# A change to a kernel

A Trainium2 kernel in raw Bass. Each change is traced through the code before it is run; then its result is given, and at the end why.

## The inputs

From the reference program:

~~~python
D_MODEL = 1024
BATCH = 1
SEQ = 512
DEPTH = 2
DEC_BATCH = 8
DEC_SEQ = 1
PAST_LEN = 1024
PAGE_SIZE = 128
ROPE_THETA = 10000.0
LN_EPS = 1e-5
NEG_INF = -1e30
ALPHA = (2 * DEPTH) ** 0.25
BETA = (8 * DEPTH) ** -0.25
N_EVEN = (DEPTH + 1) // 2
N_ODD = DEPTH // 2
WINDOW = 128
SWA_HEADS = 8
SWA_KV_HEADS = 2
SWA_HEAD_DIM = 64
SWA_GROUP = SWA_HEADS // SWA_KV_HEADS
RET_HEADS = 8
RET_DK = 64
RET_DV = 64
RET_CHUNK = 128
SWA_Q_W = SWA_HEADS * SWA_HEAD_DIM
SWA_KV_W = SWA_KV_HEADS * SWA_HEAD_DIM
RET_QK_W = RET_HEADS * RET_DK
RET_V_W = RET_HEADS * RET_DV
EVEN_SPLITS = (SWA_Q_W, SWA_KV_W, SWA_KV_W, RET_QK_W, RET_QK_W, RET_V_W, RET_V_W)
EVEN_IN_W = SWA_Q_W + 2 * SWA_KV_W + 2 * RET_QK_W + 2 * RET_V_W
EVEN_OUT_W = SWA_Q_W + RET_V_W
MLA_HEADS = 8
MLA_Q_RANK = 256
MLA_KV_RANK = 128
MLA_NOPE = 64
MLA_ROPE = 32
MLA_V = 64
MLA_IN_W = MLA_Q_RANK + MLA_KV_RANK + MLA_ROPE
MLA_ROW_W = MLA_KV_RANK + MLA_ROPE
Q_BLOCK = 128
N_MEM = 256
MEM_HEADS = 4
MOE_TOP_K = 2
~~~

The reference program's inputs, by name, type and shape:

~~~text
x_prompt: float32 [1, 512, 1024]
x_sample: float32 [8, 1, 1024]
mem_prompt: float32 [1, 256, 1024]
cache_swa_k: float32 [1, 8, 128, 2, 64]
cache_swa_v: float32 [1, 8, 128, 2, 64]
state_ret: float32 [1, 8, 8, 64, 64]
cache_mla: float32 [1, 80, 128, 160]
page_table: int32 [8, 8]
cache_mem_k: float32 [2, 8, 256, 4, 64]
cache_mem_v: float32 [2, 8, 256, 4, 64]
w_in_even: float32 [1, 1024, 2816]
swa_sink: float32 [1, 8]
ret_gn_g: float32 [1, 512]
ret_gn_b: float32 [1, 512]
w_out_even: float32 [1, 1024, 1024]
w_in_odd: float32 [1, 1024, 416]
mla_q_norm: float32 [1, 256]
mla_kv_norm: float32 [1, 128]
w_uq: float32 [1, 256, 768]
w_uk: float32 [1, 128, 8, 64]
w_uv: float32 [1, 128, 8, 64]
w_out_odd: float32 [1, 512, 1024]
w_mem_q: float32 [2, 1024, 256]
w_mem_k: float32 [2, 1024, 256]
w_mem_v: float32 [2, 1024, 256]
w_mem_o: float32 [2, 256, 1024]
moe_w_group: float32 [2, 1024, 4]
moe_b_group: float32 [2, 4]
moe_w_router: float32 [2, 1024, 16]
moe_b_router: float32 [2, 16]
moe_w_in: float32 [2, 16, 1024, 512]
moe_w_out: float32 [2, 16, 256, 1024]
ln_g: float32 [2, 3, 1024]
ln_b: float32 [2, 3, 1024]
~~~

## The kernel

This version passes the check below. Parts that the changes do not touch are left out, as marked.

~~~python
from contextlib import ExitStack
import numpy as np
import concourse.bass as bass
# ... lines 4 to 9 stand in the diff
P = 128
D = 1024
KD = D // P
SEQ = 512
DB = 8
T = SEQ + DB
HALF = T // 2
NT = 5
ROWS = [128, 128, 128, 128, 8]
PAST = 1024
DEPTH = 2
ALPHA = (2 * DEPTH) ** 0.25
EPS = 1e-5
NEG = -1e30
NE = 16
DE = 256
# ... lines 26 to 33 stand in the diff
def shape_constants():
    f = np.float32
# ... lines 36 to 58 left out
    qdec = np.exp((i[None, None, :] + 1) * lg[hp][:, :, None])
    kdec = np.exp((P - 1 - i)[:, None] * lg[None, :]) * 0.125
    sdec = np.exp(P * lg[hp])
    sdec1 = np.exp(lg[hp])
    bh = np.arange(64) // 8
# ... lines 64 to 70 stand in the diff
    small[:64, 16:24] = newmask
# ... lines 72 to 88 stand in the diff
        out.append((second, i))
# ... lines 90 to 95 stand in the diff
    jobs += [("xT", -1, t) for t in range(NT)]
    jobs += [("memT", m) for m in range(2)]
# ... lines 98 to 110 left out
    for l in range(DEPTH):
# ... lines 112 to 132 left out
        for g in range(4):
            jobs += [("kcT", l, g)] + ([("msS", l, g - 1)] if g else [])
# ... lines 135 to 142 stand in the diff
def decoder_step(nc, io, outs):
    (y_prompt, y_sample, swa_k_p, swa_v_p, ret_p, mla_p, mem_k_p, mem_v_p,
     swa_k_s, swa_v_s, ret_s, mla_s) = outs
    JOBS = psum_jobs()
    J = {key: n for n, key in enumerate(JOBS)}
    assert len(J) == len(JOBS)
    W = []
    def piece(name, src, shape, last):
        W.append((name, src, shape, last))
# ... lines 152 to 156 left out
    for i, last in enumerate(ein_last):
# ... lines 158 to 162 left out
    for l in range(DEPTH):
# ... lines 164 to 175 left out
                piece(("out", l, i), io["w_out_odd"][0, 256 * i:256 * i + 256].rearrange("(k p) n -> p k n", p=P),
                      (2, 1024), ("y", 3, 4))
# ... lines 178 to 189 stand in the diff
        def sem(name):
            return ctx.enter_context(nc.semaphore(name))
        PS = ctx.enter_context(nc.psum_tensor("PS", [P, 4, 1024], F32))
        ring = sb("ring", [P, SLOTS, PIECE])
        x = sb("x", [P, NT, D])
        xT = sb("xT", [P, KD, T])
        oT = xT
        ident = sb("ident", [P, P])
        cosf = sb("cosf", [P, T])
        sinf = sb("sinf", [P, T])
        rope_t = sb("rope_t", [P, NT, 64])
# ... lines 201 to 207 stand in the diff
        wr = sb("wr", [P, DEPTH, KD, 20])
        rb = sb("rb", [P, DEPTH, 20])
        ptab = sb("ptab", [1, 64], I32)
        pbuf = sb("pbuf", [P, 2, 1024])
        pT = sb("pT", [P, 2, 1024])
# ... lines 213 to 223 left out
        arena = sb("arena", [P, ARENA])
        at = [0]
        def part(*dims, at0=None):
            n = int(np.prod(dims))
            o = at[0] if at0 is None else at0
            if at0 is None:
                at[0] += n
                assert at[0] <= ARENA, at[0]
            v = arena[:, o:o + n]
            names = "abcde"[:len(dims)]
            if len(dims) > 1:
                v = v.rearrange("p (" + " ".join(names) + ") -> p " + " ".join(names),
                                **{c: d for c, d in zip(names, dims)})
            return v
# ... lines 238 to 249 left out
        S = part(4, 64)
# ... lines 251 to 265 left out
        at[0] = 0
# ... lines 267 to 270 left out
        sTm = part(2, 32)
# ... lines 272 to 292 stand in the diff
        cqT = part(2, T)
# ... lines 294 to 319 left out
        names = ["x_loaded", "mem_loaded", "const_in", "ident_in", "router_in", "sink_in", "gn_in", "cache_in",
                 "state_in", "newk_in", "kc_in", "vc_in", "odd_in", "ptab_in", "pages_in", "ln_in", "stored",
# ... lines 322 to 332 stand in the diff
        def full(eng, key):
            n = J[key]
            eng.wait_ge(pair_full[n % 4], n // 4 + 1)
        def free(ins, key):
            ins.then_inc(pair_free[J[key] % 4], 1)
        def taken(eng, key):
            n = J[key]
# ... lines 340 to 353 stand in the diff
        ATT += [("mem0", i, b) for i, b in enumerate(MEM_BLOCKS)]
# ... lines 355 to 365 left out
        def _(sp):
            def load(dst, src, signal):
                sp.dma_start(dst, src).then_inc(s[signal], 16)
            for t in range(NT):
                src = io["x_prompt"][0, t * P:t * P + P] if t < 4 else io["x_sample"].rearrange("b s d -> (b s) d")
                load(x[0:ROWS[t], t, :], src, "x_loaded")
            load(ident[:, :], io["c_ident"], "ident_in")
            load(arena[:, 2048:4096].rearrange("p (a b) -> p a b", a=2),
# ... lines 374 to 385 stand in the diff
                        for pg in range(NPAGE):
                            i = b * NPAGE + pg
                            r = sp.value_load(ptab[0:1, i:i + 1], min_val=0, max_val=79)
                            page = io["cache_mla"][0, bass.ds(r, 1)].rearrange("o p r -> p (o r)")
# ... lines 390 to 395 stand in the diff
            def load(dst, src, signal):
                pool.dma_start(dst, src).then_inc(s[signal], 16)
            def store(dst, src):
                pool.dma_start(dst, src).then_inc(s["stored"], 16)
# ... lines 400 to 404 left out
            def power(v):
                n_rstd[0] += 1
# ... lines 407 to 417 stand in the diff
                    pool.tensor_tensor(x[0:r, t, :], x[0:r, t, :], lnb[0:r, 0, :], ALU.mult).then_inc(s["pool_step"], 1)
# ... lines 419 to 424 stand in the diff
            load(decay[:, :, :], io["c_decay"], "const_in")
# ... lines 426 to 430 left out
            for l in range(DEPTH):
                load(wr[:, l, :, 0:4], io["moe_w_group"][l].rearrange("(k p) n -> p k n", p=P), "router_in")
# ... lines 433 to 438 stand in the diff
                    taken(pool, ("mkv", l, m))
# ... lines 440 to 466 left out
            for n in range(1, 4):
                if n > 1:
                    full(pool, ("retO", n - 1))
# ... lines 470 to 475 stand in the diff
                    full(pool, ("sU", j - 1))
                pool.tensor_tensor(vmk[0:8, :, :], v_tok[0:8, 4, 128 + j * P:256 + j * P].unsqueeze(1).to_broadcast([8, 8, P]),
                                   small[0:8, 24:32].unsqueeze(2).to_broadcast([8, 8, P]), ALU.mult).then_inc(s["vm_ready"], 1)
# ... lines 479 to 488 left out
            for l in range(DEPTH):
                if l == 1:
# ... lines 491 to 493 left out
                    for t in range(NT):
                        power(rms[0:ROWS[t], t % 2, 2:4])
                        pool.wait_ge(s["oin_ready"], t + 1)
                        dst = mla_p[0, 0, t * P:t * P + P] if t < 4 else mla_s[0].rearrange("b s r -> (b s) r")
# ... lines 498 to 502 left out
                pool.wait_ge(s["x_ready"], NT * (3 * l + 1))
                load_ln(3 * l + 1)
                for b in range(DB):
                    for dst, name, sg in ((Kc, "cache_mem_k", "kc_in"), (Vc, "cache_mem_v", "vc_in")):
                        load(dst[:, b, :, :], io[name][l, b].rearrange("(c p) h d -> p c (h d)", p=P), sg)
# ... lines 508 to 513 stand in the diff
                    pool.nop().then_inc(s["moe_done"], 1)
            for t in range(NT):
                dst = y_prompt[0, t * P:t * P + P] if t < 4 else y_sample.rearrange("b s d -> (b s) d")
# ... lines 517 to 519 left out
        def _(pe):
            def open_(key):
                n = J[key]
                if n >= 4:
                    pe.wait_ge(pair_free[n % 4], n // 4)
                return PS[:, n % 4, :]
            def close(mm, key):
                mm.then_inc(pair_full[J[key] % 4], 1)
            def transpose_x(i):
                for t in range(NT):
# ... lines 530 to 532 left out
                    pe.wait_ge(s["x_loaded"], 16 * NT) if i < 0 else pe.wait_ge(s["x_ready"], NT * i + t + 1)
# ... lines 534 to 550 left out
                def step_t(i):
                    key = att_key(kind, "T", i)
                    o = open_(key)
                    g, w = blocks[i][2:]
                    pe.wait_ge(s["probs_ready"], base + i + 1)
                    b = pbuf[:, (base + i) % 2, :].rearrange("p (g w) -> p g w", g=g)
                    for c in range(w // P):
                        for h in range(g):
                            col = (c * g + h) * P
                            mm = pe.transpose(o[:, col:col + P], b[:, h, c * P:c * P + P], ident[:, :])
                    close(mm, key)
# ... lines 562 to 861 left out
            def experts(l):
# ... lines 863 to 866 left out
                for t in range(NT):
                    for k in range(KD):
# ... lines 869 to 911 stand in the diff
                o = open_(key)
# ... lines 913 to 916 left out
                def oin_back(t):
# ... lines 918 to 920 left out
                    pe.wait_ge(s["oin_ready"], t + 1)
# ... lines 922 to 1077 left out
        def _(act):
            def copy(dst, src):
                return act.activation(dst, src, ACT.Copy)
            def take(key, dst, src):
                full(act, key)
                free(copy(dst, src(pair(key)) if callable(src) else src), key)
# ... lines 1084 to 1086 left out
                    take(("xT", i, t), xT[:, :, tile_cols(t)], lambda o: o[:, 0:KD * r].rearrange("p (k q) -> p k q", k=KD))
# ... lines 1088 to 1132 left out
                def exps(i):
                    n = base + i
                    g = blocks[i][2]
                    act.wait_ge(s["negmax_ready"], n + 1)
                    if kind == "swa":
                        act.activation(sinke[:, n % 2, :], sinke[:, n % 2, :], ACT.Exp)
                    for h in range(g):
                        ins = act.activation(prob_view(kind, i)[:, h, :], score_view(kind, i)[:, h, :], ACT.Exp,
                                             bias=negmax[:, n % 2, h:h + 1], scale=SCALE[kind],
                                             accum_out=rowsum[:, n % 2, h:h + 1])
                    free(ins, att_key(kind, "S", i))
# ... lines 1144 to 1186 left out
            def cross_attention(l):
# ... lines 1188 to 1190 left out
                def take_scores(g):
                    key = ("msS", l, g)
                    full(act, key)
                    for q in range(2):
                        dst = sTm[:, :, 8 * g:8 * g + 8].rearrange("p c (b x q) -> p q c b x", b=2, q=2)[:, q]
                        ins = copy(dst, pair(key)[:, 512 * q:512 * q + 8].rearrange("p (c b x) -> p c b x", c=2, b=2))
# ... lines 1197 to 1202 left out
                row_exps(sRm, 32, 256, 0.125, False)
# ... lines 1204 to 1230 stand in the diff
                def back(t):
# ... lines 1232 to 1239 left out
                for t in range(NT):
# ... lines 1241 to 1243 left out
                    if t:
                        act.wait_ge(s["sq_done"], t)
                    act.activation(scratch[0:r, 0:256], pair(key)[0:r, 0:256], ACT.Square, accum_out=rms[0:r, t % 2, 0:1])
                    act.activation(scratch[0:r, 256:384], pair(key)[0:r, 256:384], ACT.Square,
                                   accum_out=rms[0:r, t % 2, 1:2]).then_inc(s["sq_done"], 1)
# ... lines 1249 to 1294 left out
        def _(dve):
            steps = [0]
            def link(ins):
                ins.then_inc(s["vec_step"], 1)
                steps[0] += 1
                dve.wait_ge(s["vec_step"], steps[0])
# ... lines 1301 to 1409 left out
            def gated(n):
# ... lines 1411 to 1436 left out
                dve.tensor_tensor(flat, flat, g_s[0:r, n, :], ALU.mult).then_inc(s["gated_ready"], 1)
# ... lines 1438 to 1456 left out
            def norm(i):
                def stats(t):
                    r = ROWS[t]
                    xt = x[0:r, t, :]
                    if i:
                        dve.wait_ge(s["x_ready"], NT * (i - 1) + t + 1)
                    else:
                        dve.wait_ge(s["x_loaded"], 16 * NT)
                    if i % 3 < 2:
                        key = ("y", i, t)
                        full(dve, key)
# ... lines 1468 to 1475 stand in the diff
                    return variance(dve.tensor_scalar(rstd[0:r, t % 2, 0:1], mv_t[0:r, t % 2, 1:2], EPS, None, ALU.add))
                def normalise(t, n):
                    r = ROWS[t]
                    xt = x[0:r, t, :]
# ... lines 1480 to 1483 left out
                for t in range(NT):
                    more = stats(t + 1) if t + 1 < NT else None
# ... lines 1486 to 1494 left out
            def router(l):
# ... lines 1496 to 1503 left out
                wide = lambda i: rs[:, i, :].unsqueeze(2).to_broadcast([P, NT, 4])
                link(dve.tensor_reduce(rs[:, 0, :], gl, AX.X, ALU.max))
                first_max(oh, rs[:, 0, :], gl, rB)
                dve.tensor_tensor(rA, gl, wide(0), ALU.subtract).then_inc(s["router_neg"], 1)
# ... lines 1508 to 1513 left out
                link(dve.scalar_tensor_tensor(el4, oh1, NEG, el4, ALU.mult, ALU.add))
# ... lines 1515 to 1559 stand in the diff
                for t in range(NT):
# ... lines 1561 to 1567 left out
                    dve.wait_ge(s["sq_done"], t + 1)
                    dve.tensor_scalar(m[:, 2:3], m[:, 0:1], 1.0 / 256, EPS, ALU.mult, ALU.add)
                    dve.wait_ge(s["rstd_ready"], variance(dve.tensor_scalar(m[:, 3:4], m[:, 1:2], 1.0 / 128, EPS, ALU.mult, ALU.add)))
# ... lines 1571 to 1577 left out
                    dve.tensor_copy(kr4[0:r, t % 2, :].rearrange("p (a b) -> p a b", a=4),
                                    kr.unsqueeze(1).to_broadcast([r, 4, 32])).then_inc(s["oin_ready"], 1)
                def rotate(t):
# ... lines 1581 to 1583 left out
                    if t:
                        dve.wait_ge(s["qrtok_ready"], t)
# ... lines 1586 to 1594 left out
                        dve.tensor_tensor(q, q, u, ALU.add).then_inc(s["qrtok_ready"], 1)
# ... lines 1596 to 1599 left out
                def take(key, dst, src):
                    full(dve, key)
                    free(dve.tensor_copy(dst, src), key)
# ... lines 1603 to 1633 left out
def kernel(**inputs):
# ... lines 1635 to 1639 left out
    arrays, io = {}, {}
# ... lines 1641 to 1650 left out
    for name, a in given.items():
        arrays[f"in_{name}_dram"] = a
        io[name] = nc.dram_tensor(f"in_{name}_dram", a.shape, _mybir.dt.from_np(a.dtype), kind="ExternalInput").ap()
# ... lines 1654 to 1658 left out
~~~

## The check

Each version is built for the chip and then run in the instruction-level simulator with its race detector on. The run must end, and the outputs must be finite and agree with the reference within bounds. A version can fail by a data race, a semaphore race, a deadlock, NaN or inf, wrong values, a read of memory that it has not written, or a refusal by the build. The simulator fills memory that was never written with NaN and refuses most reads of bytes that still belong to an earlier tile. The race detector takes semaphore waits and drains, with what follows from them, as order. Queue order serves between TensorE's matmuls and transposes, except in the row-tile case below; on another engine it does not order a compute instruction's write after an earlier compute instruction's read, whatever the distance. It also counts as data races, when nothing orders them, two engines on one PSUM bank and 32-partition quadrant, reads included; two matmuls from different row tiles of one tiling mode into one bank and quadrant; and two Pool instructions in which different Q7 cores both read or both write the same 16 partitions, the cores being counted from each operand's start partition. A wait on an engine's compute instruction covers its earlier compute instructions. Most reads of SBUF or PSUM bytes last written under another tensor's name are refused, padding included.

## Change 1, to the kernel above

~~~diff
--- before.py
+++ after.py
@@ -4,6 +4,7 @@
 from concourse import mybir
 F32 = mybir.dt.float32
 I32 = mybir.dt.int32
+U32 = mybir.dt.uint32
 ALU = mybir.AluOpType
 ACT = mybir.ActivationFunctionType
 AX = mybir.AxisListType
@@ -26,8 +27,13 @@
 NPAGE = 8
 ROW_W = 160
 SLOTS = 5
-ARENA = 21600
+ARENA = 21500
 PIECE = 2048
+EXTRA_SLOTS = 4
+CAP = 96
+SPILL = 2 * T // (CAP + 1)
+NB = NE + SPILL
+STEPS = (T - 1) // CAP
 EIN_W = 2816
 def tile_cols(t):
     return slice(t * P, t * P + ROWS[t])
@@ -64,7 +70,7 @@
     newmask = np.where(bh[:, None] == np.arange(8)[None, :], 0.0, NEG)
     vmask = np.eye(8)
     iota4 = np.tile(np.arange(4) - 8.0, (P, 1))
-    small = np.zeros((P, 64), f)
+    small = np.zeros((P, 96), f)
     small[:, 0:8] = kdec
     small[:, 8:12] = sdec
     small[:, 12:16] = sdec1
@@ -72,17 +78,25 @@
     small[:8, 24:32] = vmask
     small[:, 32:36] = iota4
     small[:, 36:44] = -0.5
+    small[:, 44:60] = np.arange(16)
+    small[:, 60:60 + STEPS] = CAP * np.arange(1, STEPS + 1)
+    route = np.zeros((P, 4, P), f)
+    route[:, 0] = i[:, None] < i[None, :]
+    route[:, 1] = 1.0
+    before = np.arange(NE)[None, :] < np.arange(NE)[:, None]
+    route[:, 2:4] = before.reshape(1, 2, P)
+    tokens = np.arange(P, dtype=np.int32)[:, None] + P * np.arange(NT, dtype=np.int32)[None, :]
     return {
         "c_ident": np.eye(P, dtype=f),
         "c_cos": cos_f.astype(f), "c_sin": sin_f.astype(f),
         "c_rope": np.ascontiguousarray(rope_t, f),
         "c_band": band,
         "c_decay": np.ascontiguousarray(decay.astype(f)[:, by_bank]), "c_qdec": qdec.astype(f), "c_small": small,
+        "c_route": route, "c_tokens": tokens.astype(np.uint32), "c_no_tokens": np.zeros((CAP, NB), np.uint32), "c_no_row": np.zeros((1, 1, D), f),
     }
 SWA_BLOCKS = [(n, 4 * kv, 4, 128 if n == 0 else 256) for n in range(4) for kv in range(2)]
 MEM_BLOCKS = [(n, 0, 4, 256) for n in range(4)]
 MLA_BLOCKS = [(n, h, 2, 128 * (n + 1)) for n in range(4) for h in range(0, 8, 2)]
-MOE_BLOCKS = [(e, t) for e in range(NE) for t in range(NT)]
 def pipelined(first, second, third, n):
     out = [(first, 0)] + ([(first, 1)] if n > 1 else [])
     for i in range(n):
@@ -90,6 +104,13 @@
         if i + 2 < n:
             out.append((first, i + 2))
         out.append((third, i))
+    return out
+def expert_order():
+    out = [("X", 0), ("X", 1), ("H", 0)]
+    for e in range(NE):
+        out += [("X", e + 2)] if e + 2 < NE else []
+        out += [("H", e + 1)] if e + 1 < NE else []
+        out += [("Y", e)]
     return out
 def psum_jobs():
     jobs = []
@@ -135,8 +156,8 @@
         jobs += [("msS", l, 3), ("msR", l), ("msT", l), ("msO", l)]
         jobs += [("y", 3 * l + 1, t) for t in range(NT)]
         jobs += [("xT", 3 * l + 1, t) for t in range(NT)]
-        jobs += [("rt", l)]
-        jobs += [("moe" + s, l, i) for s, i in pipelined("H", "T", "Y", len(MOE_BLOCKS))]
+        jobs += [("rt", l), ("rank", l)]
+        jobs += [("moe" + s, l, e) for s, e in expert_order()]
         if l == 0:
             jobs += [("xT", 2, t) for t in range(NT)]
     return jobs
@@ -178,12 +199,21 @@
         piece(("mq", l), io["w_mem_q"][l].rearrange("(k p) n -> p k n", p=P), (8, 256), ("mq", l, 1))
         piece(("mo", l), io["w_mem_o"][l].rearrange("(k p) n -> p k n", p=P), (2, 1024), ("y", 3 * l + 1, 4))
         for e in range(NE):
-            last = NT * e + NT - 1
             for i in range(2):
                 piece(("wi", l, e, i), io["moe_w_in"][l, e, 512 * i:512 * i + 512].rearrange("(k p) n -> p k n", p=P),
-                      (4, 512), ("moeH", l, last))
-            piece(("wo", l, e), io["moe_w_out"][l, e].rearrange("(k p) n -> p k n", p=P), (2, 1024), ("moeY", l, last))
+                      (4, 512), ("moeH", l, e))
+            piece(("wo", l, e), io["moe_w_out"][l, e].rearrange("(k p) n -> p k n", p=P), (2, 1024), ("moeY", l, e))
     WI = {w[0]: n for n, w in enumerate(W)}
+    PLACE, held = [], {}
+    for n, (name, src, shape, last) in enumerate(W):
+        slots = range(SLOTS + EXTRA_SLOTS if name[0] in ("wi", "wo") else SLOTS)
+        slot = min(slots, key=lambda q: J[W[held[q][-1]][3]] if q in held else -1)
+        before = held.setdefault(slot, [])
+        PLACE.append((slot, len(before), before[-1] if before else None))
+        before.append(n)
+    x_rows = nc.dram_tensor("x_rows", (T, D), F32, kind="Internal").ap()
+    slot_tokens = nc.dram_tensor("slot_tokens", (CAP * NB, 1), U32, kind="Internal").ap()
+    y_rows = nc.dram_tensor("y_rows", (CAP * NB, D), F32, kind="Internal").ap()
     with ExitStack() as ctx:
         def sb(name, shape, dt=F32):
             return ctx.enter_context(nc.sbuf_tensor(name, shape, dt))
@@ -201,7 +231,12 @@
         band = sb("band", [P, 256])
         decay = sb("decay", [P, 8, P])
         qdec = sb("qdec", [P, 4, P])
-        small = sb("small", [P, 64])
+        small = sb("small", [P, 96])
+        route = qdec
+        tokens = sb("tokens", [P, NT], U32)
+        places = sb("places", [P, 2, NT], U32)
+        block_tokens = sb("block_tokens", [CAP, NB], U32)
+        spill = sb("spill", [1, 1 + SPILL], I32)
         lnb = sb("lnb", [P, 2, D])
         mkT = sb("mkT", [P, DEPTH, 2, 256])
         mv = sb("mv", [P, DEPTH, 2, 256])
@@ -272,21 +307,30 @@
         sRm = part(256)
         pTm = part(2, 32)
         at[0] = 0
-        acc = part(NT, D)
-        ex = part(2, 256)
-        actb = part(2, 256)
-        aTb = part(2, 2, P)
+        xs = part(3, D)
+        xsT = part(2, KD, CAP)
+        ex = part(2, 2, CAP)
+        actT = part(2, 2, CAP)
+        ybuf = part(2, D)
         L = part(NT, 20)
         rA = part(NT, 4)
         rB = part(NT, 4)
-        rC = part(NT, 4)
         oh = part(NT, 4)
         oh1 = part(NT, 4)
         oh2 = part(NT, 4)
         el4 = part(NT, 4)
         prod = part(NT, 16)
-        gates = part(NT, 16)
         rs = part(12, NT)
+        picks = part(2, NT, NE)
+        picked = part(NT, NE)
+        sel = part(2, NT, NE)
+        more = part(NE, STEPS)
+        pre = part(NE, NE)
+        pl = part(6, 2, NT)
+        per_e = part(3, NE)
+        sp_f = part(1 + SPILL)
+        assert at[0] <= ARENA - EXTRA_SLOTS * PIECE
+        y_of = (pbuf, pT)
         at[0] = 0
         cqn = part(2, 256)
         kr4 = part(2, P)
@@ -322,11 +366,16 @@
                  "mk_stored", "var_ready", "rstd_ready", "x_ready", "ln_norm", "swapped", "rope_done", "negmax_ready", "probs_ready",
                  "vec_step", "act_step", "pool_step", "g_exp", "qd_ready", "vm_ready", "gated_ready",
                  "row_neg", "row_exp", "row_probs", "router_neg", "router_exp", "moe_exp",
-                 "moe_done", "sq_done", "qrS_zero", "oin_ready", "qrtok_ready"]
+                 "moe_done", "picks_ready", "places_ready", "route_in", "tokens_in", "table_out", "scattered",
+                 "block_tokens_in", "x_out", "y_scaled", "combined", "sq_done", "qrS_zero", "oin_ready", "qrtok_ready"]
         s = {n: sem(n) for n in names}
         pair_full = [sem(f"pair_full{i}") for i in range(4)]
         pair_free = [sem(f"pair_free{i}") for i in range(4)]
-        slot_landed = [sem(f"slot_landed{i}") for i in range(SLOTS)]
+        slot_landed = [sem(f"slot_landed{i}") for i in range(SLOTS + EXTRA_SLOTS)]
+        xs_in = [sem(f"xs_in{i}") for i in range(3)]
+        y_out = [sem(f"y_out{i}") for i in range(2)]
+        y_in = [sem(f"y_in{i}") for i in range(2)]
+        spill_s = [{n: sem(f"spill{l}_{n}") for n in ("weights_in", "xs_in", "pe", "act", "dve", "y_out")} for l in range(DEPTH)]
         n_stored = [0]
         def pair(key):
             return PS[:, J[key] % 4, :]
@@ -340,14 +389,22 @@
             eng.wait_ge(pair_free[n % 4], n // 4 + 1)
         def wview(name):
             n = WI[name]
-            shape = W[n][2]
-            v = ring[:, n % SLOTS, 0:int(np.prod(shape))]
+            shape, slot = W[n][2], PLACE[n][0]
+            size = int(np.prod(shape))
+            at_ = ARENA - (SLOTS + EXTRA_SLOTS - slot) * PIECE
+            v = ring[:, slot, 0:size] if slot < SLOTS else arena[:, at_:at_ + size]
             if len(shape) == 2:
                 v = v.rearrange("p (a b) -> p a b", a=shape[0])
             return v
         def landed(eng, name):
             n = WI[name]
-            eng.wait_ge(slot_landed[n % SLOTS], 16 * (n // SLOTS + 1))
+            eng.wait_ge(slot_landed[PLACE[n][0]], 16 * (PLACE[n][1] + 1))
+        def uses(n, bufs, l, i):
+            return l * len(range(i % bufs, n, bufs)) + i // bufs + 1
+        def spilled(eng, l):
+            eng.wait_ge(s["places_ready"], l + 1)
+            count = eng.value_load(spill[0:1, 0:1], min_val=0, max_val=SPILL)
+            return eng.If(count > 0)
         def bank_pos(h):
             return 2 * (h % 2) + h // 2
         ATT = [("swa", i, b) for i, b in enumerate(SWA_BLOCKS)]
@@ -374,12 +431,32 @@
                  io["mem_prompt"][0].rearrange("(m p) d -> p m d", p=P), "mem_loaded")
             def load_piece(n):
                 name, src, shape, last = W[n]
-                if n >= SLOTS:
-                    full(sp, W[n - SLOTS][3])
-                sp.dma_start(wview(name), src).then_inc(slot_landed[n % SLOTS], 16)
+                slot, use, before = PLACE[n]
+                if before is not None:
+                    full(sp, W[before][3])
+                if slot >= SLOTS:
+                    sp.wait_ge(s["x_ready"], NT * 3 * name[1] + 1)
+                sp.dma_start(wview(name), src).then_inc(slot_landed[slot], 16)
+            def spilled_weights(l, n):
+                sem_ = spill_s[l]
+                with spilled(sp, l):
+                    for slot in range(3):
+                        full(sp, W[max(m for m in range(n) if PLACE[m][0] == slot)][3])
+                    for j in range(SPILL):
+                        if j:
+                            sp.wait_ge(sem_["pe"], 3 * j)
+                        e = sp.value_load(spill[0:1, 1 + j:2 + j], min_val=0, max_val=NE - 1)
+                        sp.dma_start(ring[:, 0:2, :].rearrange("p a (k n) -> p (a k) n", n=512),
+                                     io["moe_w_in"][l, bass.ds(e, 1)].rearrange("o (k p) n -> p (o k) n", p=P)
+                                     ).then_inc(sem_["weights_in"], 16)
+                        sp.dma_start(ring[:, 2, :].rearrange("p (k n) -> p k n", k=2),
+                                     io["moe_w_out"][l, bass.ds(e, 1)].rearrange("o (k p) n -> p (o k) n", p=P)
+                                     ).then_inc(sem_["weights_in"], 16)
+                    sp.wait_ge(sem_["pe"], 3 * SPILL)
             pages_before = WI[("uk",)]
             for n in range(len(W)):
                 if n == pages_before:
+                    spilled_weights(0, n)
                     sp.wait_ge(s["ptab_in"], 16)
                     sp.wait_ge(s["moe_done"], 1)
                     for b in range(DB):
@@ -390,6 +467,7 @@
                             sp.dma_start(nat[:, i, :], page[:, 0:P]).then_inc(s["pages_in"], 16)
                             sp.dma_start(natr[:, 32 * i:32 * i + 32], page[:, P:ROW_W]).then_inc(s["pages_in"], 16)
                 load_piece(n)
+            spilled_weights(1, len(W))
         @block.gpsimd
         def _(pool):
             step = [0]
@@ -407,11 +485,16 @@
                 pool.wait_ge(s["var_ready"], n_rstd[0])
                 pool.tensor_tensor(v, v, small[0:v.shape[0], 36:36 + v.shape[1]], ALU.pow).then_inc(s["rstd_ready"], 1)
             def norm_gains(i):
+                if i % 3 == 2:
+                    for t in range(2):
+                        outputs_in(i // 3, t)
                 pool.wait_ge(s["ln_in"], 32 * (i + 1))
                 power(rstd[0:ROWS[0], 0, 0:1])
                 for t in range(NT):
                     if t + 1 < NT:
                         power(rstd[0:ROWS[t + 1], (t + 1) % 2, 0:1])
+                    if i % 3 == 2 and t + 2 < NT:
+                        outputs_in(i // 3, t + 2)
                     n = NT * i + t
                     r = ROWS[t]
                     pool.wait_ge(s["ln_norm"], n + 1)
@@ -419,6 +502,45 @@
                     step[0] += 1
                     pool.wait_ge(s["pool_step"], step[0])
                     pool.tensor_tensor(x[0:r, t, :], x[0:r, t, :], lnb[0:r, 1, :], ALU.add).then_inc(s["x_ready"], 1)
+            def outputs_in(l, t):
+                if t >= 2:
+                    pool.wait_ge(s["combined"], NT * l + t - 1)
+                r = ROWS[t]
+                for c in range(2):
+                    pool.indirect_dma_start(y_of[c][0:r, t % 2, :], None, y_rows[:, :],
+                                            bass.IndirectOffsetOnAxis(ap=places[0:r, c, t:t + 1], axis=0)).then_inc(y_in[t % 2], 16)
+            def dispatch(l):
+                for t in range(NT):
+                    pool.dma_start(x_rows[t * P:t * P + ROWS[t], :], x[0:ROWS[t], t, :]).then_inc(s["x_out"], 16)
+                pool.wait_ge(s["tokens_in"], 16)
+                pool.wait_ge(s["table_out"], 32)
+                pool.wait_ge(s["places_ready"], l + 1)
+                for t in range(NT):
+                    r = ROWS[t]
+                    for c in range(2):
+                        pool.indirect_dma_start(slot_tokens[:, :], bass.IndirectOffsetOnAxis(ap=places[0:r, c, t:t + 1], axis=0),
+                                                tokens[0:r, t:t + 1], None).then_inc(s["scattered"], 16)
+                pool.wait_ge(s["scattered"], 16 * 2 * NT * (l + 1))
+                load(block_tokens[:, :], slot_tokens.rearrange("(s b) o -> s (b o)", b=NB), "block_tokens_in")
+                pool.wait_ge(s["block_tokens_in"], 16 * (l + 1))
+                pool.wait_ge(s["x_out"], 16 * NT * (l + 1))
+                def rows_in(buf, b, signal):
+                    pool.indirect_dma_start(xs[0:CAP, buf, :], None, x_rows[:, :],
+                                            bass.IndirectOffsetOnAxis(ap=block_tokens[:, b:b + 1], axis=0)).then_inc(signal, 16)
+                for e in range(NE):
+                    if e >= 3:
+                        full(pool, ("moeX", l, e - 3))
+                    rows_in(e % 3, e, xs_in[e % 3])
+                sem_ = spill_s[l]
+                with spilled(pool, l):
+                    full(pool, ("moeX", l, NE - 1))
+                    for j in range(SPILL):
+                        if j:
+                            pool.wait_ge(sem_["pe"], 3 * j)
+                        rows_in(0, NE + j, sem_["xs_in"])
+                    pool.wait_ge(sem_["y_out"], 16 * SPILL)
+                for i in range(2):
+                    pool.wait_ge(y_out[i], 16 * NE // 2 * (l + 1))
             load(cosf[:, :], io["c_cos"], "const_in")
             load(sinf[:, :], io["c_sin"], "const_in")
             load(band[:, :], io["c_band"], "const_in")
@@ -433,6 +555,10 @@
                 load(wr[:, l, :, 4:20], io["moe_w_router"][l].rearrange("(k p) n -> p k n", p=P), "router_in")
                 load(rb[:, l, 0:4], io["moe_b_group"][l].partition_broadcast(P), "router_in")
                 load(rb[:, l, 4:20], io["moe_b_router"][l].partition_broadcast(P), "router_in")
+            load(tokens[:, :], io["c_tokens"], "tokens_in")
+            pool.dma_start(slot_tokens.rearrange("(s b) o -> s (b o)", b=NB), io["c_no_tokens"]).then_inc(s["table_out"], 16)
+            pool.dma_start(y_rows.rearrange("(s b) d -> s b d", b=NB)[:, NE:, :], io["c_no_row"].to_broadcast([CAP, SPILL, D])
+                           ).then_inc(s["table_out"], 16)
             load(ptab[:, :], io["page_table"].rearrange("(o b) g -> o (b g)", o=1), "ptab_in")
             for l in range(DEPTH):
                 for m in range(2):
@@ -470,6 +596,8 @@
                 pool.tensor_tensor(qd, qrT[:, :, tile_cols(n)], qdec[:, :, :], ALU.mult).then_inc(s["qd_ready"], 1)
                 power(st[:, 16:24])
             power(st[:, 16:24])
+            pool.wait_ge(s["qd_ready"], 3)
+            load(route[:, :, :], io["c_route"], "route_in")
             full(pool, ("retO", 3))
             for j in range(4):
                 if j:
@@ -508,6 +636,7 @@
                 norm_gains(3 * l + 1)
                 pool.wait_ge(s["x_ready"], NT * (3 * l + 2))
                 load_ln(3 * l + 2)
+                dispatch(l)
                 norm_gains(3 * l + 2)
                 pool.wait_ge(s["x_ready"], NT * (3 * l + 3))
                 if l == 0:
@@ -869,43 +998,71 @@
                         mm = pe.matmul(o[0:ROWS[t], t * 32:t * 32 + 20], xT[:, k, tile_cols(t)], wr[:, l, k, :],
                                        start=(k == 0), stop=(k == KD - 1))
                 close(mm, key)
-                base = l * len(MOE_BLOCKS)
-                def step_h(i):
-                    e, t = MOE_BLOCKS[i]
-                    key = ("moeH", l, i)
+                key = ("rank", l)
+                o = open_(key)
+                pe.wait_ge(s["route_in"], 16)
+                pe.wait_ge(s["picks_ready"], l + 1)
+                for t in range(NT + 1):
+                    for u in range(min(t + 1, NT)):
+                        r = ROWS[u]
+                        mm = pe.matmul(o[:, 16 * t:16 * t + 16], route[0:r, 0 if u == t else 1, :], picked[0:r, u, :],
+                                       start=(u == 0), stop=(u == min(t, NT - 1)))
+                close(mm, key)
+                def rows_to_features(o, src):
+                    for k in range(KD):
+                        col = 512 * (k // 4) + CAP * (k % 4)
+                        mm = pe.transpose(o[:, col:col + CAP], src[0:CAP, k * P:k * P + P], ident[0:CAP, 0:CAP])
+                    return mm
+                def hidden(o, w, xT_):
+                    for c in range(4):
+                        col = 512 * (c // 2) + CAP * (c % 2)
+                        for k in range(KD):
+                            mm = pe.matmul(o[:, col:col + CAP], w(k)[:, c * P:c * P + P], xT_[:, k, :], start=(k == 0), stop=(k == KD - 1))
+                    return mm
+                def output(o, w, a):
+                    for h in range(2):
+                        for c in range(2):
+                            mm = pe.matmul(o[0:CAP, 512 * h:512 * h + 512], a[:, c, :], w[:, c, 512 * h:512 * h + 512],
+                                           start=(c == 0), stop=(c == 1))
+                    return mm
+                def step_x(e):
+                    key = ("moeX", l, e)
                     o = open_(key)
+                    pe.wait_ge(xs_in[e % 3], 16 * uses(NE, 3, l, e))
+                    close(rows_to_features(o, xs[:, e % 3, :]), key)
+                def step_h(e):
+                    key = ("moeH", l, e)
+                    o = open_(key)
+                    taken(pe, ("moeX", l, e))
                     for c in range(2):
                         landed(pe, ("wi", l, e, c))
-                        w = wview(("wi", l, e, c))
-                        for k in range(4):
-                            mm = pe.matmul(o[0:ROWS[t], 0:512], xT[:, 4 * c + k, tile_cols(t)], w[:, k, :],
-                                           start=(c == 0 and k == 0), stop=(c == 1 and k == 3))
-                    close(mm, key)
-                def step_t(i):
-                    e, t = MOE_BLOCKS[i]
-                    r = ROWS[t]
-                    key = ("moeT", l, i)
-                    o = open_(key)
-                    taken(pe, ("moeH", l, i))
-                    for c in range(2):
-                        mm = pe.transpose(o[:, c * P:c * P + r], actb[0:r, i % 2, c * P:c * P + P], ident[0:r, 0:r])
-                    close(mm, key)
-                def step_y(i):
-                    e, t = MOE_BLOCKS[i]
-                    r = ROWS[t]
-                    key = ("moeY", l, i)
+                    w = [wview(("wi", l, e, c)) for c in range(2)]
+                    close(hidden(o, lambda k: w[k // 4][:, k % 4, :], xsT[:, e % 2, :, :]), key)
+                def step_y(e):
+                    key = ("moeY", l, e)
                     o = open_(key)
                     landed(pe, ("wo", l, e))
-                    w = wview(("wo", l, e))
-                    taken(pe, ("moeT", l, i))
-                    for h in range(2):
-                        for c in range(2):
-                            mm = pe.matmul(o[0:r, 512 * h:512 * h + 512], aTb[:, i % 2, c, 0:r], w[:, c, 512 * h:512 * h + 512],
-                                           start=(c == 0), stop=(c == 1))
-                    close(mm, key)
-                steps = {"H": step_h, "T": step_t, "Y": step_y}
-                for st_, i in pipelined("H", "T", "Y", len(MOE_BLOCKS)):
-                    steps[st_](i)
+                    taken(pe, ("moeH", l, e))
+                    close(output(o, wview(("wo", l, e)), actT[:, e % 2, :, :]), key)
+                steps = {"X": step_x, "H": step_h, "Y": step_y}
+                for st_, e in expert_order():
+                    steps[st_](e)
+                sem_ = spill_s[l]
+                with spilled(pe, l):
+                    for e in range(NE - 3, NE):
+                        taken(pe, ("moeY", l, e))
+                    taken(pe, ("moeH", l, NE - 1))
+                    win = ring[:, 0:2, :].rearrange("p a (k n) -> p (a k) n", n=512)
+                    for j in range(SPILL):
+                        pe.wait_ge(sem_["xs_in"], 16 * (j + 1))
+                        rows_to_features(PS[:, 0, :], xs[:, 0, :]).then_inc(sem_["pe"], 1)
+                        pe.wait_ge(sem_["act"], 3 * j + 1)
+                        pe.wait_ge(sem_["weights_in"], 32 * (j + 1))
+                        hidden(PS[:, 1, :], lambda k: win[:, k, :], xsT[:, 0, :, :]).then_inc(sem_["pe"], 1)
+                        pe.wait_ge(sem_["dve"], 4 * (j + 1))
+                        if j:
+                            pe.wait_ge(sem_["act"], 3 * j)
+                        output(PS[:, 2, :], ring[:, 2, :].rearrange("p (k n) -> p k n", k=2), actT[:, 0, :, :]).then_inc(sem_["pe"], 1)
             def latent_attention():
                 taken(pe, ("xT", 2, 4))
                 key = ("ukT",)
@@ -1204,27 +1361,56 @@
                 take(("msT", l), pTm, lambda o: o[:, 0:64].rearrange("p (c r) -> p c r", c=2))
                 take(("msO", l), oT[:, 0:2, 512:520], lambda o: o[:, 0:16].rearrange("p (c b) -> p c b", c=2))
             def experts(l):
-                base = l * len(MOE_BLOCKS)
                 for n in range(2):
                     act.wait_ge(s["router_neg"], 2 * l + n + 1)
                     v = (rA, rs[:, 5:6, :])[n]
                     act.activation(v, v, ACT.Exp).then_inc(s["router_exp"], 1)
-                def exps(i):
-                    e, t = MOE_BLOCKS[i]
-                    key = ("moeH", l, i)
+                def features(o):
+                    return o.rearrange("p (a n) -> p a n", a=2)[:, :, 0:4 * CAP].rearrange("p a (k q) -> p a k q", k=4)
+                def xsT_of(i):
+                    return xsT[:, i, :, :].rearrange("p (a k) q -> p a k q", a=2)
+                def step_x(e):
+                    if e >= 2:
+                        full(act, ("moeH", l, e - 2))
+                    take(("moeX", l, e), xsT_of(e % 2), features)
+                def step_h(e):
+                    key = ("moeH", l, e)
                     full(act, key)
-                    if i >= 2:
-                        taken(act, ("moeH", l, i - 2))
-                    act.activation(ex[0:ROWS[t], i % 2, :], pair(key)[0:ROWS[t], 0:DE], ACT.Exp, scale=-1.0
+                    if e >= 2:
+                        taken(act, ("moeH", l, e - 2))
+                    act.activation(ex[:, e % 2, :, :], pair(key)[:, 0:2 * CAP].rearrange("p (c q) -> p c q", c=2), ACT.Exp, scale=-1.0
                                    ).then_inc(s["moe_exp"], 1)
-                exps(0)
-                for i, (e, t) in enumerate(MOE_BLOCKS):
-                    if i + 1 < len(MOE_BLOCKS):
-                        exps(i + 1)
-                    if i >= 2:
-                        full(act, ("moeY", l, i - 2))
+                def step_y(e):
+                    key = ("moeY", l, e)
+                    if e >= 2:
+                        act.wait_ge(y_out[e % 2], 16 * uses(NE, 2, l, e - 2))
+                    take(key, ybuf[0:CAP, e % 2, :], lambda o: o[0:CAP, :])
+                    taken(act, key)
+                    act.dma_start(y_rows.rearrange("(s b) d -> s b d", b=NB)[:, e, :], ybuf[0:CAP, e % 2, :]).then_inc(y_out[e % 2], 16)
+                steps = {"X": step_x, "H": step_h, "Y": step_y}
+                for st_, e in expert_order():
+                    steps[st_](e)
+                sem_ = spill_s[l]
+                with spilled(act, l):
+                    act.wait_ge(y_out[0], 16 * uses(NE, 2, l, NE - 2))
+                    for j in range(SPILL):
+                        act.wait_ge(sem_["pe"], 3 * j + 1)
+                        copy(xsT_of(0), features(PS[:, 0, :])).then_inc(sem_["act"], 1)
+                        act.wait_ge(sem_["pe"], 3 * j + 2)
+                        act.activation(ex[:, 0, :, :], PS[:, 1, 0:2 * CAP].rearrange("p (c q) -> p c q", c=2), ACT.Exp, scale=-1.0
+                                       ).then_inc(sem_["act"], 1)
+                        act.wait_ge(sem_["pe"], 3 * j + 3)
+                        if j:
+                            act.wait_ge(sem_["y_out"], 16 * j)
+                        copy(ybuf[0:CAP, 0, :], PS[0:CAP, 2, :]).then_inc(sem_["act"], 1)
+                        act.wait_ge(sem_["act"], 3 * j + 3)
+                        act.dma_start(y_rows.rearrange("(s b) d -> s b d", b=NB)[:, NE + j, :], ybuf[0:CAP, 0, :]
+                                      ).then_inc(sem_["y_out"], 16)
+                for t in range(NT):
                     r = ROWS[t]
-                    take(("moeT", l, i), aTb[:, i % 2, :, 0:r], lambda o: o[:, 0:256].rearrange("p (c q) -> p c q", c=2)[:, :, 0:r])
+                    act.wait_ge(y_in[t % 2], 32 * uses(NT, 2, l, t))
+                    v = y_of[0][0:r, t % 2, :]
+                    act.activation(v, v, ACT.Copy, scale=rs[0:r, 8, t:t + 1]).then_inc(s["y_scaled"], 1)
             def latent_attention():
                 take(("ukT",), ukT, lambda o: o[:, 0:512].rearrange("p (c q) -> p c q", c=4))
                 act.wait_ge(s["odd_in"], 32)
@@ -1468,8 +1654,12 @@
                         free(dve.scalar_tensor_tensor(xt, xt, ALPHA, pair(key)[0:r, :], ALU.mult, ALU.add), key)
                         taken(dve, key)
                     else:
-                        taken(dve, ("moeY", i // 3, len(MOE_BLOCKS) - NT + t))
-                        link(dve.scalar_tensor_tensor(xt, xt, ALPHA, acc[0:r, t, :], ALU.mult, ALU.add))
+                        n = NT * (i // 3) + t + 1
+                        dve.wait_ge(s["y_scaled"], n)
+                        y1, y2 = (y_of[c][0:r, t % 2, :] for c in range(2))
+                        link(dve.scalar_tensor_tensor(y1, y2, rs[0:r, 9, t:t + 1], y1, ALU.mult, ALU.add))
+                        dve.scalar_tensor_tensor(xt, xt, ALPHA, y1, ALU.mult, ALU.add).then_inc(s["combined"], 1)
+                        dve.wait_ge(s["combined"], n)
                     dve.bn_stats(bns[0:r, 0, :], xt[:, 0:512])
                     link(dve.bn_stats(bns[0:r, 1, :], xt[:, 512:1024]))
                     link(dve.bn_aggr(mv_t[0:r, t % 2, :], bns[0:r, :, :]))
@@ -1515,45 +1705,83 @@
                 link(dve.tensor_reduce(rs[:, 2, :], el4, AX.X, ALU.max))
                 first_max(oh2, rs[:, 2, :], el4, rB)
                 dve.tensor_tensor(rs[:, 5, :], rs[:, 2, :], rs[:, 1, :], ALU.subtract).then_inc(s["router_neg"], 1)
+                for c, o_c in enumerate((oh1, oh2)):
+                    link(dve.tensor_tensor(picks[:, c].rearrange("p t (g e) -> p t g e", g=4), oh.unsqueeze(3).to_broadcast([P, NT, 4, 4]),
+                                           o_c.unsqueeze(2).to_broadcast([P, NT, 4, 4]), ALU.mult))
+                dve.tensor_tensor(picked, picks[:, 0], picks[:, 1], ALU.add).then_inc(s["picks_ready"], 1)
                 dve.wait_ge(s["router_exp"], 2 * l + 2)
                 link(dve.tensor_reduce(rs[:, 6, :], rA, AX.X, ALU.add))
                 link(dve.scalar_tensor_tensor(rs[:, 7, :], rs[:, 5, :], 1.0, rs[:, 6, :], ALU.add, ALU.mult))
                 link(dve.reciprocal(rs[:, 8, :], rs[:, 7, :]))
                 link(dve.tensor_tensor(rs[:, 9, :], rs[:, 8, :], rs[:, 5, :], ALU.mult))
-                link(dve.tensor_tensor(rB, oh1, wide(8), ALU.mult))
-                link(dve.tensor_tensor(rC, oh2, wide(9), ALU.mult))
-                link(dve.tensor_tensor(rB, rB, rC, ALU.add))
-                link(dve.tensor_tensor(gates.rearrange("p t (g e) -> p t g e", g=4), oh.unsqueeze(3).to_broadcast([P, NT, 4, 4]),
-                                       rB.unsqueeze(2).to_broadcast([P, NT, 4, 4]), ALU.mult))
+                key = ("rank", l)
+                full(dve, key)
+                o = pair(key)
+                iota, steps_ = small[:, 44:44 + NE], small[:, 60:60 + STEPS]
+                spills, spills_before, spills_to = (per_e[:, i, :] for i in range(3))
+                link(dve.tensor_tensor(more, o[:, 16 * NT:16 * NT + NE].unsqueeze(2).to_broadcast([P, NE, STEPS]),
+                                       steps_.unsqueeze(1).to_broadcast([P, NE, STEPS]), ALU.is_gt))
+                link(dve.tensor_reduce(spills, more, AX.X, ALU.add))
+                link(dve.tensor_tensor(pre, spills.unsqueeze(1).to_broadcast([P, NE, NE]),
+                                       route[:, 2:4, :].rearrange("p a (b c) -> p (a b) c", c=NE), ALU.mult))
+                link(dve.tensor_reduce(spills_before, pre, AX.X, ALU.add))
+                link(dve.tensor_tensor(spills_to, spills_before, spills, ALU.add))
+                rank, expert, before, step, blk, place = (pl[:, i] for i in range(6))
+                sel_of = lambda v: v.unsqueeze(1).to_broadcast([P, 2 * NT, NE])
+                picks_f, sel_f = (v.rearrange("p c t e -> p (c t) e") for v in (picks, sel))
+                flat = lambda v: v.rearrange("p c t -> p (c t)")
+                for c in range(2):
+                    ins = dve.tensor_tensor(sel[:, c], picks[:, c], o[:, 0:16 * NT].rearrange("p (t e) -> p t e", t=NT), ALU.mult)
+                free(ins, key)
+                taken(dve, key)
+                link(dve.tensor_reduce(flat(rank), sel_f, AX.X, ALU.add))
+                link(dve.tensor_tensor(sel_f, picks_f, sel_of(iota), ALU.mult))
+                link(dve.tensor_reduce(flat(expert), sel_f, AX.X, ALU.add))
+                link(dve.tensor_tensor(sel_f, picks_f, sel_of(spills_before), ALU.mult))
+                link(dve.tensor_reduce(flat(before), sel_f, AX.X, ALU.add))
+                m = more.rearrange("p e s -> p (e s)")[:, 0:2 * NT * STEPS].rearrange("p (n s) -> p n s", s=STEPS)
+                link(dve.tensor_tensor(m, flat(rank).unsqueeze(2).to_broadcast([P, 2 * NT, STEPS]),
+                                       steps_.unsqueeze(1).to_broadcast([P, 2 * NT, STEPS]), ALU.is_ge))
+                link(dve.tensor_reduce(flat(step), m, AX.X, ALU.add))
+                link(dve.tensor_tensor(blk, before, step, ALU.add))
+                link(dve.scalar_tensor_tensor(blk, blk, float(NE - 1), expert, ALU.add, ALU.subtract))
+                link(dve.tensor_scalar(before, step, 1.0, None, ALU.min))
+                link(dve.tensor_tensor(blk, blk, before, ALU.mult))
+                link(dve.tensor_tensor(blk, blk, expert, ALU.add))
+                link(dve.scalar_tensor_tensor(place, step, -float(CAP), rank, ALU.mult, ALU.add))
+                link(dve.scalar_tensor_tensor(places[:, :, :], place, float(NB), blk, ALU.mult, ALU.add))
+                sel1 = pre.rearrange("p a b -> p (a b)")[0:1, 0:SPILL * NE].rearrange("p (j e) -> p j e", e=NE)
+                link(dve.tensor_tensor(sel1, spills_to[0:1, :].unsqueeze(1).to_broadcast([1, SPILL, NE]),
+                                       small[0:1, 44:44 + SPILL].unsqueeze(2).to_broadcast([1, SPILL, NE]), ALU.is_le))
+                link(dve.tensor_copy(sp_f[0:1, 0:1], spills_to[0:1, NE - 1:NE]))
+                link(dve.tensor_reduce(sp_f[0:1, 1:], sel1, AX.X, ALU.add))
+                dve.tensor_scalar(spill[:, :], sp_f[0:1, :], float(NE - 1), None, ALU.min).then_inc(s["places_ready"], 1)
             def experts(l):
                 router(l)
-                base = l * len(MOE_BLOCKS)
-                def swiglu(i):
-                    e, t = MOE_BLOCKS[i]
-                    r = ROWS[t]
-                    key = ("moeH", l, i)
-                    o = pair(key)
-                    sg = ex[0:r, i % 2, :]
-                    dve.wait_ge(s["moe_exp"], base + i + 1)
+                def gated_units(o, sg, dst, link=link):
+                    a, b = (o[:, 512 * i:512 * i + 2 * CAP].rearrange("p (c q) -> p c q", c=2) for i in range(2))
                     link(dve.tensor_scalar(sg, sg, 1.0, None, ALU.add))
                     link(dve.reciprocal(sg, sg))
-                    link(dve.tensor_tensor(sg, o[0:r, 0:DE], sg, ALU.mult))
-                    if i >= 2:
-                        full(dve, ("moeT", l, i - 2))
-                    free(dve.tensor_tensor(actb[0:r, i % 2, :], o[0:r, DE:2 * DE], sg, ALU.mult), key)
-                swiglu(0)
-                for i, (e, t) in enumerate(MOE_BLOCKS):
-                    if i + 1 < len(MOE_BLOCKS):
-                        swiglu(i + 1)
-                    r = ROWS[t]
-                    key = ("moeY", l, i)
-                    full(dve, key)
-                    gate = gates[0:r, t, e:e + 1]
-                    if e == 0:
-                        free(dve.tensor_scalar(acc[0:r, t, :], pair(key)[0:r, :], gate, None, ALU.mult), key)
-                    else:
-                        taken(dve, ("moeY", l, i - NT))
-                        free(dve.scalar_tensor_tensor(acc[0:r, t, :], pair(key)[0:r, :], gate, acc[0:r, t, :], ALU.mult, ALU.add), key)
+                    link(dve.tensor_tensor(sg, a, sg, ALU.mult))
+                    return dve.tensor_tensor(dst, b, sg, ALU.mult)
+                for e in range(NE):
+                    key = ("moeH", l, e)
+                    dve.wait_ge(s["moe_exp"], NE * l + e + 1)
+                    if e >= 2:
+                        full(dve, ("moeY", l, e - 2))
+                    free(gated_units(pair(key), ex[:, e % 2, :, :], actT[:, e % 2, :, :]), key)
+                sem_ = spill_s[l]
+                def link_spilled(ins):
+                    ins.then_inc(sem_["dve"], 1)
+                    steps_s[0] += 1
+                    dve.wait_ge(sem_["dve"], steps_s[0])
+                with spilled(dve, l):
+                    steps_s = [0]
+                    full(dve, ("moeY", l, NE - 1))
+                    for j in range(SPILL):
+                        dve.wait_ge(sem_["act"], 3 * j + 2)
+                        gated_units(PS[:, 1, :], ex[:, 0, :, :], actT[:, 0, :, :], link_spilled).then_inc(sem_["dve"], 1)
+                        steps_s[0] += 1
             def latent_attention():
                 dve.wait_ge(s["odd_in"], 32)
                 dve.memset(qrS, 0.0).then_inc(s["qrS_zero"], 1)
~~~

### Trace

1. Hunks in order.
   - Constants: `ARENA` 21600→21500, `EXTRA_SLOTS = 4`, `CAP = 96`, `SPILL = 1040 // 97 = 10`, `NB = 26`, `STEPS = 519 // 96 = 5`. `small` widens to 96 columns; `c_route`, `c_tokens`, `c_no_tokens` and `c_no_row` are new.
   - Jobs: `rank`, then moeX/H/Y per expert instead of per (expert, tile).
   - Weight placement: `PLACE`, with four extra slots in the arena's top 8192 words. Three Internal DRAM tensors are added.
   - SBUF: `route = qdec`, `tokens`, `places`, `block_tokens`, `spill`. The arena's MoE layout is new; `y_of = (pbuf, pT)`.
   - New semaphores. SP gets `spilled_weights`; Pool gets `dispatch` and `outputs_in`; PE, ACT and DVE get new expert loops and a conditional spill path; `stats` adds two scaled rows.

2. Arena bytes. xs 3072, xsT 1536 (4608), ex 384, actT 384 (5376), ybuf 2048 (7424), L 100, rA to el4 120 (7644), prod 80, rs 60 (7784), picks 160, picked 80, sel 160 (8184), more 80, pre 256, pl 60, per_e 48, sp_f 11: 8639 words. The limit is 21500 − 8192 = 13308, so the assert holds. Outside the arena, `small` adds 128 B and the four tiles 20 + 40 + 104 + 44 = 208 B, 336 B in all against 400 B given back. Padding to 32 B would make it 32 + 64 + 128 + 64 + 128 = 416, 16 more than returned. The other tiles' total is left out, so the sum cannot be formed; a small risk of refusal stays. The other phases' `part` sums are likewise partly unseen.

3. Can an extra slot be filled while an earlier phase still uses those bytes? `sp.wait_ge(s["x_ready"], NT * 3 * name[1] + 1)` gives 1 for l=0 and 16 for l=1: the first tile after the mixer's norm. That signal is Pool's, after DVE's `ln_norm` and PE's `y(3l,0)`, so mixer work ahead of it in those programs is covered. Cross-attention does run concurrently, from offset 0: `Kc` and `Vc` are 8·2·256 = 4096 each, then unseen parts, then 64 + 256 + 64. Even another 4096 gives 12672, below 13308. Whether mixer stores from the arena are awaited first lies in lines left out. In the other direction, pages wait for `moe_done`, after all expert reads.

4. Placement. Empty slots rate −1, so slots 0–4 fill first and wi/wo take the extras. `full(sp, W[before][3])` waits for the last user of the same slot, and `landed` counts uses per slot. For SP's order, the wait for x_ready 1 comes at the first wi piece that lands in an extra slot, after the mixer pieces of that layer were issued. No circle forms.

5. Routing constants. `route[:, 0]` is strict lower order, `route[:, 1]` ones. For t=0 only u=0 contributes; for t=2, u=0,1 with ones and u=2 strict; for t=5, u=0..4 all ones, giving counts. Stop falls at u=4. All 128 output partitions are written; inputs use `picked[0:r, u, :]`. The six column groups share a bank, but they run one after another, so a later start cannot damage an unfinished sum. This rests on the Trainium skill's PSUM page, where a first matmul clears bits and not data.

6. Placement arithmetic. Spills = ceil(count/96) − 1. Block: (before + step + 15 − expert)·min(step,1) + expert gives the expert for step 0 and 16 + before + step − 1 otherwise. Row = place·26 + blk, matching `"(s b) d -> s b d"`. Could spills pass 10? 96K + E ≤ 1040 with at most 520 per expert: E=2 gives K ≤ 10, E=1 gives 5. No. `sel1` needs 160 of `pre`'s 256 elements, `m` 50 of `more`'s 80. The integer outputs are conversions from fp32. Each PSUM read pairs with an SBUF operand, so the one-PSUM-input limit is kept.

7. `route` on `qdec`: the load follows `pool.wait_ge(s["qd_ready"], 3)`, and the loop over n=1..3 makes three increments. PE waits `route_in`; DVE's read of `route[:, 2:4]` follows `full(dve, key)` of rank, hence that wait too.

8. Dispatch. x goes to x_rows after x_ready 10 (l=0). Ten scatters write distinct places; `scattered` is awaited at 160, 320 in total. Stale tokens in layer 1 are valid rows, and unset entries are 0 after `table_out` 32. Every xs row is therefore finite. Whether the race detector counts unordered scatters into one DRAM tensor by real rows or by whole tensor is not printed; real rows are disjoint.

9. xs rotation: expert 3 waits `full(moeX,0)`. `uses(16,3,l,e)`: per layer 6, 5, 5; e=15 in l=0 waits 16·6. An increment for e=3 comes only after PE passed e=0's wait, so no semaphore ambiguity. Layer 1's first fills follow the y_out totals of 16·8 each.

10. Expert pipeline. Jobs X0 X1 H0 X2 H1 Y0 X3 H2 Y1 take the four pairs in turn, 0 1 2 3 0 1 2 3 0 counted from X0's. H1 needs X0 freed by ACT, X3 needs H0 freed by DVE, Y1 needs H1. ACT's X2 waits full H0, which PE issued already. DVE at e=2 waits Y0, which precedes H2 on PE. End: X15 H14 Y13 H15 Y14 Y15. No cycle. H columns 0, 96, 512, 608 are the two gate and two up halves; ACT reads before DVE by `moe_exp`. ACT's store waits `taken(act, key)`; ybuf reuse at e=2 waits y_out 16.

11. Spill path. The last four jobs, Y13, H15, Y14 and Y15, fill all four pairs, and PE waits for each. Per j: PE 3, ACT 3, DVE 3 links + 1 = 4, weights 32, all matched by waits. PE's write of pair 0 for j=1 follows dve 4, which follows ACT's exp and thus its copy; pair 2 waits act 3j. Slots 0–2 wait for their latest holders, and SP waits pe 30 before ring loads resume. After the branch, PE's xT(2) waits x_ready, and Pool waited y_out 160. If an odd-layer piece preceded `("uk",)`, this could stall; PE's first weight job after layer 0's experts is `ukT`, so uk first fits, though that list is left out.

12. Combine. `outputs_in` 0 and 1 precede the first `power`; t=2 waits `combined` 1, t=4 waits 3. y_in waits: t=0 32, t=2 64, t=4 96; layer 1 t=0 128, since three uses precede. DVE links y1 before the sum and waits `combined` before bn_stats. pbuf and pT were last read by PE attention, long ordered before. For power(1), DVE's stats(1) needs y_in[1], already issued: no circle.

13. The new early read of `oh2` after `first_max`: whether its last op is linked is left out. The `oh1` pattern, read at once by the `el4` update, fits a linked ending.

14. Weighing: no printed line leads to a fault. The remaining doubts are the SBUF total, scatters under the detector, and unseen stores beside the extra slots. The riskiest new access is the arena-slot load beside other phases, closed by the wait on `x_ready` and the 13308-word boundary. The forecast is that it will pass.

Verdict before the run: it passes the check (chance of passing: 73 in 100).

### Result

The version passed the check.

## Why change 1 passed

A near version failed with a semaphore race:

~~~text
SemaphoreRace: PE (I-4611) waits for semaphore $148 xs_in >= 16, which can be met by Pool (I-2302) (incremented it to 16) and also by Pool (I-2308) (incremented it to 48): on hardware the wait may pass after either.
~~~

From that version to this one (the hunks that bear on the fault; 7 others are left out):

~~~diff
--- before.py
+++ after.py
@@ -368,9 +368,12 @@
                  "row_neg", "row_exp", "row_probs", "router_neg", "router_exp", "moe_exp",
                  "moe_done", "picks_ready", "places_ready", "route_in", "tokens_in", "table_out", "scattered",
-                 "block_tokens_in", "x_out", "xs_in", "y_out", "y_in", "y_scaled", "combined", "sq_done", "qrS_zero", "oin_ready", "qrtok_ready"]
+                 "block_tokens_in", "x_out", "y_scaled", "combined", "sq_done", "qrS_zero", "oin_ready", "qrtok_ready"]
         s = {n: sem(n) for n in names}
         pair_full = [sem(f"pair_full{i}") for i in range(4)]
         pair_free = [sem(f"pair_free{i}") for i in range(4)]
         slot_landed = [sem(f"slot_landed{i}") for i in range(SLOTS + EXTRA_SLOTS)]
+        xs_in = [sem(f"xs_in{i}") for i in range(3)]
+        y_out = [sem(f"y_out{i}") for i in range(2)]
+        y_in = [sem(f"y_in{i}") for i in range(2)]
         spill_s = [{n: sem(f"spill{l}_{n}") for n in ("weights_in", "xs_in", "pe", "act", "dve", "y_out")} for l in range(DEPTH)]
         n_stored = [0]
@@ -397,4 +400,6 @@
             n = WI[name]
             eng.wait_ge(slot_landed[PLACE[n][0]], 16 * (PLACE[n][1] + 1))
+        def uses(n, bufs, l, i):
+            return l * len(range(i % bufs, n, bufs)) + i // bufs + 1
         def spilled(eng, l):
             eng.wait_ge(s["places_ready"], l + 1)
@@ -526,5 +531,5 @@
                     if e >= 3:
                         full(pool, ("moeX", l, e - 3))
-                    rows_in(e % 3, e, s["xs_in"])
+                    rows_in(e % 3, e, xs_in[e % 3])
                 sem_ = spill_s[l]
                 with spilled(pool, l):
@@ -1021,5 +1029,5 @@
                     key = ("moeX", l, e)
                     o = open_(key)
-                    pe.wait_ge(s["xs_in"], 16 * (NE * l + e + 1))
+                    pe.wait_ge(xs_in[e % 3], 16 * uses(NE, 3, l, e))
                     close(rows_to_features(o, xs[:, e % 3, :]), key)
                 def step_h(e):
~~~

The weak place is the three-deep prefetch of expert rows. For e = 0, 1 and 2 Pool issues `rows_in` with no wait between them, since `full(pool, ("moeX", l, e - 3))` starts at e = 3.

In the near version all three gathers raised one `xs_in`, and PE waited for 16, 32 and 48. The message shows the wait for 16 being met by the increment to 16 or by the one to 48. It names the Pool instructions only as I-2302 and I-2308; likely they are the first and third gathers. A wait for 16 therefore did not say that buffer 0 had landed.

The deciding rule is in the message and in the Trainium skill's DMA page: two DMAs in flight on one semaphore can satisfy a wait early, so each in-flight slot needs its own.

Here `rows_in(e % 3, e, xs_in[e % 3])` and `pe.wait_ge(xs_in[e % 3], 16 * uses(NE, 3, l, e))` give each buffer a semaphore. Its next increment, for e = 3, comes only after `moeX` 0 is full, hence after PE passed the wait for e = 0. In layer 1 `uses` adds 6, 5 or 5 earlier fills. What the near version would have read on a chip was not run.

The trace in hindsight. Step 9 decided it: one `xs_in` per buffer, and the increment for expert 3 ordered behind PE's wait for expert 0. Step 12 did the like for `y_in`. Two side figures are loose: step 6's ceil(count/96) − 1 holds only for an expert that has tokens, since the code gives 0 for a count of 0, and with the 32 B padding that step 2 supposes the arena would give back 384 B, not 400.

Steps 2, 3, 11 and 13 rested on lines left out; in step 3 the size of `Kc` and `Vc` was inferred from the printed loads and "even another 4096" was a guess, and step 13 inferred the link in `first_max`. The pass settles that the SBUF total fits and that the checker accepts the ten scatters of step 8. Step 14 named the arena load as the riskiest access, while the near version broke at the gather semaphores that step 9 had closed.

To carry over. When a change prefetches several DMAs ahead of a consumer that waits for them one at a time, check that each buffer has its own semaphore and that its next increment is ordered after the consumer's previous wait on it, or after the increments which that wait counted.
